# A change to a kernel

A Trainium2 kernel in raw Bass. Each change is traced through the code before it is run; then its result is given, and at the end why.

## The inputs

From the reference program:

~~~python
D_MODEL = 1024
BATCH = 1
SEQ = 512
DEPTH = 1
HEAD_DIM = 64
N_HEADS_NSA = 8
N_KV_NSA = 2
GROUP_NSA = N_HEADS_NSA // N_KV_NSA
N_HEADS_DIL = 8
ROPE_THETA = 500000.0
ROPE_DIM = HEAD_DIM // 4
CMP_BLOCK = 32
CMP_STRIDE = 16
CMP_HIDDEN = 256
SLC_BLOCK = 64
SLC_TOPK = 16
WIN_NSA = 512
DIL_CONFIGS = ((128, 1), (512, 4), (2048, 16))
BAND_BLOCK = 128
SLC_CHUNK = 64
N_EXPERTS = 32
TOP_K = 4
D_FF = D_MODEL
SWIGLU_LIMIT = 7.0
SWIGLU_ALPHA = 1.702
RMS_EPS = 1e-6
NEG_INF = -1e30
FORCE_SCORE = 1e9
Q_NSA = N_HEADS_NSA * HEAD_DIM
KV_NSA = N_KV_NSA * HEAD_DIM
Q_DIL = N_HEADS_DIL * HEAD_DIM
MIX_WIDTH = Q_NSA + Q_DIL
IN_WIDTHS = (Q_NSA, KV_NSA, KV_NSA, KV_NSA, KV_NSA, KV_NSA, KV_NSA, 3 * N_HEADS_NSA, Q_DIL, Q_DIL, Q_DIL)
IN_WIDTH = sum(IN_WIDTHS)
IN_SPLITS = tuple(int(s) for s in np.cumsum(IN_WIDTHS)[:-1])
SCALE = HEAD_DIM ** -0.5
kernel_name = "hybrid_nsa_dilated_moe_layer"
_drawn_inputs = setup_inputs
def setup_inputs(seed: int = 0) -> dict:
    key = jax.random.key(seed)
    ks = jax.random.split(key, 26)
    f32 = jnp.float32
    L = DEPTH
    def nrm(k, shape, scale):
        return jax.random.normal(k, shape, f32) * scale
    def gain(k, shape):
        return 1.0 + 0.05 * jax.random.normal(k, shape, f32)
    start = jax.random.randint(ks[2], (BATCH, 1), 0, 2048, jnp.int32)
    return {
        "x": nrm(ks[0], (BATCH, SEQ, D_MODEL), 1.0),
        "c": nrm(ks[1], (BATCH, D_MODEL), 1.0),
        "positions": start + jnp.arange(SEQ, dtype=jnp.int32)[None, :],
        "w_ada": nrm(ks[3], (L, D_MODEL, 6 * D_MODEL), D_MODEL ** -0.5),
        "b_ada": nrm(ks[4], (L, 6 * D_MODEL), 0.02),
        "g_pre_mix": gain(ks[5], (L, D_MODEL)),
        "g_post_mix": gain(ks[6], (L, D_MODEL)),
        "g_pre_ffn": gain(ks[7], (L, D_MODEL)),
        "g_post_ffn": gain(ks[8], (L, D_MODEL)),
        "w_in": nrm(ks[9], (L, D_MODEL, IN_WIDTH), D_MODEL ** -0.5),
        "cmp_pos": nrm(ks[10], (L, CMP_BLOCK, HEAD_DIM), 0.1),
        "w_cmp_k1": nrm(ks[11], (L, CMP_BLOCK * HEAD_DIM, CMP_HIDDEN), (CMP_BLOCK * HEAD_DIM) ** -0.5),
        "w_cmp_k2": nrm(ks[12], (L, CMP_HIDDEN, HEAD_DIM), CMP_HIDDEN ** -0.5),
        "w_cmp_v1": nrm(ks[13], (L, CMP_BLOCK * HEAD_DIM, CMP_HIDDEN), (CMP_BLOCK * HEAD_DIM) ** -0.5),
        "w_cmp_v2": nrm(ks[14], (L, CMP_HIDDEN, HEAD_DIM), CMP_HIDDEN ** -0.5),
        "g_out_nsa": gain(ks[15], (L, Q_NSA)),
        "g_out_dil": gain(ks[16], (L, Q_DIL)),
        "w_o": nrm(ks[17], (L, MIX_WIDTH, D_MODEL), MIX_WIDTH ** -0.5),
        "w_router": nrm(ks[18], (L, D_MODEL, N_EXPERTS), D_MODEL ** -0.5),
        "b_router": nrm(ks[19], (L, N_EXPERTS), 0.01),
        "w_up": nrm(ks[20], (L, N_EXPERTS, D_MODEL, 2 * D_FF), D_MODEL ** -0.5),
        "b_up": nrm(ks[21], (L, N_EXPERTS, 2 * D_FF), 0.02),
        "w_down": nrm(ks[22], (L, N_EXPERTS, D_FF, D_MODEL), D_FF ** -0.5),
        "b_down": nrm(ks[23], (L, N_EXPERTS, D_MODEL), 0.02),
    }
def setup_inputs(seed=0):
    import zlib
    import numpy as np
    out = dict(_drawn_inputs(seed))
    spreads = {}
    factors = {'b_up': 6.024, 'b_down': 8.0}
    for name, (base, spread) in spreads.items():
        noise = np.random.default_rng([zlib.crc32(name.encode()), seed]).standard_normal(out[name].shape)
        drawn = base * np.exp(spread * noise) if base else spread * noise
        out[name] = __import__('jax').numpy.asarray(drawn.astype(out[name].dtype))
    for name, factor in factors.items():
        out[name] = (out[name] * factor).astype(out[name].dtype)
    return out
~~~

## The kernel

This version passes the check below. Parts that the changes do not touch are left out, as marked.

~~~python
from contextlib import ExitStack
import numpy as np
import concourse.bass as bass
from concourse import mybir
ALU = mybir.AluOpType
ACT = mybir.ActivationFunctionType
AX = mybir.AxisListType
F32 = mybir.dt.float32
BF16 = mybir.dt.bfloat16
I32 = mybir.dt.int32
U32 = mybir.dt.uint32
P = 128
SEQ = 512
D = 1024
NT = SEQ // P
KT = D // P
HD = 64
N_EXP = 32
# ... lines 19 to 22 left out
SLOTS = 32
# ... lines 24 to 29 left out
C_ID, C_QUART, C_KEEP = 0, 128, 130
C_TRI, C_MB, C_MULT, C_CM, C_CV, C_US, C_INVF, C_SEL4 = 130, 258, 770, 1282, 1410, 1538, 1666, 1674
C_PCOL, C_TOK, C_KEYC, C_THIRD, C_ORD, C_KEYR, C_I96, C_ALL = 1675, 1676, 1677, 1678, 1679, 1680, 1712, 1812
# ... lines 33 to 35 left out
    for at, rank in enumerate(turn):
# ... lines 37 to 46 left out
        mult = (dist >= 0) * ((dist <= 128).astype(int) + (dist % 4 == 0) + (dist % 16 == 0))
# ... lines 48 to 68 left out
def hybrid_layer(nc, a, out):
    x_d, c_d, pos_d = a["x"][0], a["c"], a["positions"]
# ... lines 71 to 76 left out
    consts = nc.inline_tensor(shape_constants(), name="shape_table").ap()
    xn2_d = nc.dram_tensor("xn2_rows", (4 * SEQ, D // 4), F32).ap()
    x2_d = nc.dram_tensor("x2_rows", (SEQ, D), F32).ap()
    y_d = nc.dram_tensor("slot_rows", (MAX_CH * SLOTS, D), F32).ap()
    bias_d = nc.dram_tensor("bias_parts", (N_EXP, 36, D // 4), BF16).ap()
    gbf_d = nc.dram_tensor("gain_row", (1, D), F32).ap()
    with ExitStack() as ctx:
        W_ALL = 53200
        arena = ctx.enter_context(nc.sbuf_tensor("arena", [P, W_ALL], F32))
        ps = ctx.enter_context(nc.psum_tensor("ps", [P, 8, 512], F32))
        def sem(name):
            return ctx.enter_context(nc.semaphore(name))
        def take(at, *shape, parts=P, dt=F32):
            n = int(np.prod(shape))
            v = arena[0:parts, at:at + (n if dt in (F32, I32, U32) else n // 2)]
            if dt != F32:
                v = v.bitcast(dt)
            if len(shape) > 1:
                names = "abcd"[:len(shape)]
                v = v.rearrange(f"p ({' '.join(names)}) -> p {' '.join(names)}",
                                **{k: s for k, s in zip(names[1:], shape[1:])})
            return v
        def bc(ap, axis, n):
            v = ap.unsqueeze(axis)
            shape = list(v.shape)
            shape[axis] = n
            return v.broadcast_to(shape)
        tiles = [[take((6 * par + n) * TILE, *((2, 2 * D) if n < 4 else (4, D))) for n in range(6)]
                 for par in range(2)]
        PRE_AT, KEEP_AT = 10 * TILE, 12 * TILE
# ... lines 107 to 113 stand in the diff
        kc = take(26624, 4, SEQ)
# ... lines 115 to 132 stand in the diff
            n = int(np.prod(shape))
            v = take(cur[0], *shape, parts=parts, dt=dt)
# ... lines 135 to 137 left out
        ident = ck[:, C_ID:C_ID + P]
# ... lines 139 to 155 left out
        kcT, vc4 = put(2, 2, 32), put(2, HD)
        sc8, cvec, ctmp = put(3, 4, 8), put(KT), put(3, KT)
# ... lines 158 to 160 left out
        cf = put(C_ALL - C_KEEP)
        def const(at, n):
            return cf[:, at - C_KEEP:at - C_KEEP + n]
        identb, trib, usb, onesb = [put(P, dt=BF16) for _ in range(4)]
        ordb, expb = put(32, dt=BF16), put(2, dt=BF16)
        mb_b = put(512, dt=BF16)
        cm_b = put(P, dt=BF16)
# ... lines 168 to 173 left out
        vt, modc, posT, vp = put(88), put(48), put(16), put(3, KT)
        ab1 = put(16)
        posi, posf = put(NT, dt=I32), put(NT)
        ang, trig, rk = put(NT, 8), put(2, NT, 8), put(2, NT, 8)
        brow = put(32)
        st, orstd = put(6, 8), put(8)
# ... lines 180 to 185 left out
        mrow = pbuf[:, 2:4, :]
# ... lines 187 to 206 left out
        picked = take(R_AT + 1856, NT, MAX_CH, parts=32, dt=BF16)
        xn2 = yrows
# ... lines 209 to 220 stand in the diff
            (kind, m), slot = RING[n]
            v = ring[slot]
            if kind == "c1":
# ... lines 224 to 233 left out
        pair_last = {pair_end(pr) - 1: pr for pr in range(8)}
# ... lines 235 to 241 stand in the diff
        vt_ps, vt_sb, row_sb, modc_ps, modc_sb = [sem(n) for n in ("vt_ps", "vt_sb", "row_sb", "modc_ps", "modc_sb")]
        chain = sem("dve_chain")
        silu_e, silu_ready, trig_in, trig_ready = [sem(n) for n in ("silu_e", "silu_ready", "trig_in", "trig_ready")]
        sumsq, ms_ready, root_ready = [sem(n) for n in ("sumsq", "ms_ready", "root_ready")]
        xn_ready, tile_tr, ev_dve, ev_act = [sem(n) for n in ("xn_ready", "tile_tr", "ev_dve", "ev_act")]
        pj_ps, pj_ev, roped, tg_ps, tg_ev, ab_ready = [
            sem(n) for n in ("pj_ps", "pj_ev", "roped", "tg_ps", "tg_ev", "ab_ready")]
        blk_ready, blk_zero, hid_u, gel_in, gel_out, hid_ready, hid_tr, hid_sb, cv_ps, cv_sb = [
            sem(n) for n in ("blk_ready", "blk_zero", "hid_u", "gel_in", "gel_out", "hid_ready", "hid_tr",
                             "hid_sb", "cv_ps", "cv_sb")]
        sc_ps, sc_in, sc_exp, pc_ready, pc_tr, pc_sb = [
            sem(n) for n in ("sc_ps", "sc_in", "sc_exp", "pc_ready", "pc_tr", "pc_sb")]
# ... lines 254 to 282 left out
        PJ = {n: NT * n for n in range(6)}
        GROUPS = [("qraw", j) for j in range(4)] + [("qrot", j) for j in range(4)] + \
                 [("dup", j) for j in range(6)] + [("kwin", j) for j in range(2)] + \
                 [("qdil", j) for j in range(4)] + [("kdil", j) for j in range(4)]
        at_group = {g: n for n, g in enumerate(GROUPS)}
        NORM_X, NORM_O, NORM_Y, NORM_H = range(4)
        SQ_BEFORE = [0, 4, 4, 12, 16]
        ORD, NCH, FIRST = 0, 32, 64
        TILE_H, TILE_2 = 0, 8
        BCONST = 12
# ... lines 293 to 318 stand in the diff
                               "wo": (wo_ps, 2 * NT * (m + 1))}[kind]
                sp.wait_ge(done, count)
            for n, ((kind, m), slot) in enumerate(RING):
                if before_in_slot(n):
                    slot_used(before_in_slot(n)[-1])
                if kind == "ada":
                    src = w_ada[:, :, m * 512:(m + 1) * 512]
                elif kind == "in":
                    src = w_in[:, :, IN_COLS[m][0]:IN_COLS[m][1]]
                elif kind == "c1":
                    src = w_c1[0]
# ... lines 330 to 336 stand in the diff
                    sp.dma_start(w2v[:, :, :], a["w_cmp_v2"][0].rearrange("(j p) d -> p j d", p=P)).then_inc(w2_in, 16)
                    sp.dma_start(wr[:, :, :], a["w_router"][0].rearrange("(p k) e -> p k e", p=P)).then_inc(wr_in, 16)
# ... lines 339 to 346 stand in the diff
            def load_tile(n, par, e):
                part = w_up[n] if n < 4 else w_dn[n - 4]
                src = part[:, bass.ds(e, 1)] if not isinstance(e, int) else part[:, e:e + 1]
                sp.dma_start(take((6 * par + n) * TILE, TILE), src.rearrange("p e n -> p (e n)"))\
                  .then_inc(tile_in[par][n], 16)
            def load_bias(b4, e):
                src = bias_d[bass.ds(e, 1)] if not isinstance(e, int) else bias_d[e:e + 1]
                sp.dma_start(biasw[0:36, b4, :], src.rearrange("e r n -> (e r) n")).then_inc(biasw_in[b4], 16)
            sp.wait_ge(bconst, BCONST)
# ... lines 356 to 368 left out
            for i in range(NT):
                sp.wait_ge(x2_ready, i + 1)
                sp.dma_start(x2_d[i * P:(i + 1) * P, :], xs[:, i, :]).then_inc(x2_out, 16)
            for i in range(NT):
                sp.wait_ge(xn_ready, NT + i + 1)
                sp.dma_start(xn2_d[4 * i * P:4 * (i + 1) * P, :].rearrange("(p h) n -> p (h n)", h=4), xn2[:, i, :])\
                  .then_inc(xn2_out, 16)
            sp.wait_ge(tile_tr, 16)
# ... lines 377 to 379 left out
            load_tile(1, 1, 1)
# ... lines 381 to 387 stand in the diff
            sp.wait_ge(idx_ready, 1)
# ... lines 389 to 412 left out
            sp.dma_start(gbf_fin, gbf_d.broadcast_to([P, D])).then_inc(x2_back, 16)
# ... lines 414 to 418 left out
                sp.dma_start(out[i * P:(i + 1) * P, :], yg[i][2]).then_inc(out_done, 16)
# ... lines 420 to 432 stand in the diff
                pool.tensor_copy(dst, const(at, n)).then_inc(bconst, 1)
# ... lines 434 to 455 stand in the diff
                    dst = osq[:, pr // 4 * 4, :]
                    pool.wait_ge(o_sq, pr + 1)
                    pool.tensor_tensor(dst, dst, osq[:, pr, :], ALU.add).then_inc(sq_added, 1)
# ... lines 459 to 506 left out
        def _(act_e):
            def root(norm):
                act_e.wait_ge(ms_ready, norm + 1)
                act_e.activation(st[:, 2, :], st[:, 1, :], ACT.Sqrt).then_inc(root_ready, 1)
# ... lines 511 to 513 left out
            def square(src, col, before):
                act_e.activation(junk, src, ACT.Square, accum_out=st[:, 0, col:col + 1]).then_inc(sumsq, 1)
# ... lines 516 to 532 stand in the diff
            def proj_evac(n):
# ... lines 534 to 540 stand in the diff
                        if i == 0 and n == 3:
                            act_e.wait_ge(tg_ps, at_group[("qrot", 3)] + 1)
                        if i == 0 and n == 4:
                            act_e.wait_ge(tg_ps, at_group[("kwin", 1)] + 1)
                        act_e.activation(stage[1 if n == 4 else 0][:, i, :], b, ACT.Copy).then_inc(pj_ev, 1)
                    elif n == 1:
                        if i == 0:
                            act_e.wait_ge(bias_split, 5)
# ... lines 549 to 656 left out
        def _(v):
            links = [0]
            def link(ins):
                links[0] += 1
                ins.then_inc(chain, 1)
                v.wait_ge(chain, links[0])
            def rstd(norm, n, width):
                ss, ms, rt_, r, t = [st[:, row, 0:n] for row in range(5)]
                v.wait_ge(sumsq, SQ_BEFORE[norm + 1])
                if norm == NORM_Y:
                    link(v.tensor_tensor(ss, ss, st[:, 0, n:2 * n], ALU.add))
                v.tensor_scalar(ms, ss, 1.0 / width, EPS, ALU.mult, ALU.add).then_inc(ms_ready, 1)
                v.wait_ge(root_ready, norm + 1)
                link(v.reciprocal(r, rt_))
                link(v.tensor_tensor(t, r, r, ALU.mult))
                link(v.tensor_tensor(t, t, ms, ALU.mult))
                link(v.tensor_scalar(t, t, -0.5, 1.5, ALU.mult, ALU.add))
                link(v.tensor_tensor(r, r, t, ALU.mult))
            link(v.memset(kcT, 0.0))
            link(v.memset(st[:, :, :], 1.0))
            v.wait_ge(silu_e, 1)
            link(v.tensor_scalar(ctmp[:, 1, :], ctmp[:, 0, :], 1.0, None, ALU.add))
# ... lines 679 to 686 stand in the diff
            C3 = 2.0 * np.pi - C1 - C2
            for w, quarter in ((0, 0.0), (1, 0.25)):
                k = rk[:, w]
# ... lines 690 to 697 left out
                if w == 0:
# ... lines 699 to 734 stand in the diff
                cos, sin = bc(trig[:, 1], 2, heads_n), bc(trig[:, 0], 2, heads_n)
                tb = [rope_t[:, m, 0:NT * heads_n * 8].rearrange("p (i h d) -> p i h d", i=NT, h=heads_n)
                      for m in range(4)]
                for dst, src, w in ((0, x1, cos), (1, x2, sin), (2, x2, cos), (3, x1, sin)):
                    ins = v.tensor_tensor(tb[dst], src, w, ALU.mult)
                link(ins)
                v.tensor_tensor(x1, tb[0], tb[1], ALU.subtract)
                v.tensor_tensor(x2, tb[2], tb[3], ALU.add).then_inc(roped, 1)
                v.wait_ge(roped, n)
            def group_evac(g):
                kind, j = GROUPS[g]
                v.wait_ge(tg_ps, g + 1)
                b = ps[:, 4 + g % 4, :]
                if kind in ("qraw", "qrot", "qdil"):
                    dst = {"qraw": qraw, "qrot": qrot, "qdil": qdil}[kind][:, j, :]
# ... lines 750 to 756 stand in the diff
                    dst = kslc[:, j - 4, :] if kind == "dup" else kwin[:, j, :] if kind == "kwin" else kdil[:, j, :]
                    v.tensor_copy(dst, b).then_inc(tg_ev, 1)
            def heads_of(buf):
                return buf.rearrange("p i (h d) -> p i h d", d=HD)
            def gain_rows(m, half, n):
                if n:
                    v.wait_ge(diag_ps, n)
                for q in range(4):
                    kt = 4 * half + q
                    col = (16, 40)[m] + kt
                    ins = v.tensor_scalar(diag[:, q, :], ident, modc[:, col:col + 1], None, ALU.mult)
                ins.then_inc(diag_ready, 1)
                v.wait_ge(diag_ps, n + 1)
                v.tensor_copy((gbm, gbf)[m][:, half * 512:(half + 1) * 512], ps[:, 2, :]).then_inc(gb_sb, 1)
                v.wait_ge(gb_sb, n + 1)
            for n in range(4, 8):
                ada_rows(n)
            for g in range(0, 4):
                group_evac(g)
# ... lines 776 to 781 stand in the diff
            v.wait_ge(blk_zero, 1)
            v.wait_ge(vt_sb, 1)
            for q in range(4):
                src = bass.AP(kc.tensor, kc.offset + q * SEQ, [[kc.ap[0][0], P], [2, 16], [16, 31]])
                ins = v.tensor_tensor(blk[:, :, q, 0:31], src, bc(posT, 2, 31), ALU.add)
# ... lines 787 to 800 stand in the diff
            v.tensor_tensor(modc[:, 16:24], ps[:, 3, 16:24], vt[:, 16:24], ALU.add)
            v.tensor_tensor(modc[:, 24:40].rearrange("p (z j) -> p z j", z=2), mp, vp[:, 0:2], ALU.add)
            v.tensor_tensor(modc[:, 40:48], ps[:, 3, 40:48], vt[:, 40:48], ALU.add).then_inc(modc_sb, 1)
            v.wait_ge(modc_sb, 2)
            link(v.scalar_tensor_tensor(out=ab2[:, 0:8], in0=modc[:, 32:40], scalar=1.0, in1=vp[:, 2],
                                        op0=ALU.add, op1=ALU.mult))
# ... lines 807 to 818 stand in the diff
            link(v.tensor_tensor(gel_t, gel_u, gel_u, ALU.mult))
            link(v.tensor_scalar(gel_t, gel_t, 0.044715, 1.0, ALU.mult, ALU.add))
            v.tensor_tensor(gel_t, gel_t, gel_u, ALU.mult).then_inc(gel_in, 1)
# ... lines 822 to 824 left out
            v.tensor_tensor(gel_u, gel_u, gel_e, ALU.mult).then_inc(hid_ready, 1)
# ... lines 826 to 828 left out
            for g in range(2):
                src = bc(hps[:, :, 64 + 32 * g:96 + 32 * g], 2, 4)
                ins = v.tensor_copy(hidv[:, :, g], src)
            ins.then_inc(hid_sb, 1)
            v.wait_ge(cv_ps, 1)
            for u in range(2):
# ... lines 835 to 850 stand in the diff
                v.wait_ge(qk_done, u + 1)
# ... lines 852 to 885 left out
            def compressed_probs():
                v.wait_ge(sc_exp, 1)
                link(v.tensor_reduce(l32, p_view, AX.X, ALU.add))
                link(v.reciprocal(l32, l32))
                link(v.tensor_tensor(sc8[:, 2], sc8[:, 1], sg4[:, :, :, 0], ALU.mult))
                link(v.tensor_tensor(p_view, p_view, bc(g32, 2, 32), ALU.mult))
                valid = const(C_CV, P).rearrange("p (i c) -> p i c", c=32)
                p4 = p_cmp.rearrange("p i (h c) -> p i h c", c=32)
                v.tensor_tensor(p4, p4, bc(valid, 2, 8), ALU.mult).then_inc(pc_ready, 1)
            def compressed_evac(g):
# ... lines 896 to 906 stand in the diff
                if u in (1, 2):
# ... lines 908 to 1017 left out
            BASE = links[0]
            PER = 5
# ... lines 1020 to 1077 left out
                    .then_inc(scaled_y, 1)
            v.wait_ge(scaled_y, NT)
# ... lines 1080 to 1086 stand in the diff
            pe.wait_ge(silu_ready, 1)
            def arrived(item):
                n = at_ring[item]
                pe.wait_ge(ring_in[RING[n][1]], 16 * (len(before_in_slot(n)) + 1))
                return ring_view(n)
            def ada(n):
                w = arrived(("ada", n))
                if n:
                    pe.wait_ge(row_sb, n)
                for j in range(KT):
                    g = j % 4
                    ins = pe.matmul(ps[32 * g:32 * g + 32, 2, :], silu_c[:, j, :], w[:, j, :],
                                    start=(j < 4), stop=(j >= 4))
                ins.then_inc(ada_ps, 1)
            def ada_t(n):
                pe.wait_ge(row_sb, n + 1)
                if 6 <= n < 10:
                    at, rows = (24, 32)[n // 8], slice(64 * (n % 2), 64 * (n % 2) + 64)
                    for j in range(KT):
                        ins = pe.matmul(ps[rows, 3, at + j:at + j + 1], mrow[:, n % 2, j:512:KT], const(C_SEL4, 1),
                                        start=True, stop=True)
                else:
                    for q in range(4):
# ... lines 1110 to 1132 stand in the diff
                w = arrived(("in", n))
                width = IN_COLS[n][1] - IN_COLS[n][0]
                for i in range(NT):
                    t = PJ[n] + i
                    if t >= 2:
                        pe.wait_ge(pj_ev, t - 1)
                    for kt in range(KT):
                        ins = pe.matmul(ps[:, t % 2, 0:width], hT[:, kt, i * P:(i + 1) * P], w[:, kt, :],
                                        start=(kt == 0), stop=(kt == KT - 1))
                    ins.then_inc(pj_ps, 1)
                    if i in between:
                        between[i]()
            def with_ada(n):
                def second():
                    ada_t(n)
                    ada(n + 1)
                return {0: lambda: ada(n), 1: second, 2: lambda: ada_t(n + 1)}
# ... lines 1150 to 1164 left out
            def gain_product(n, bank_free):
                pe.wait_ge(diag_ready, n + 1)
                pe.wait_ge(*bank_free)
                for q in range(4):
                    ins = pe.matmul(ps[:, 2, q * P:(q + 1) * P], ones_f, diag[:, q, :], start=True, stop=True)
                ins.then_inc(diag_ps, 1)
# ... lines 1171 to 1199 left out
            project(0, with_ada(4))
# ... lines 1201 to 1238 stand in the diff
                w = P * (i + 1)
# ... lines 1240 to 1242 left out
                for h in range(2):
                    rows = slice(HD * h, HD * h + HD)
# ... lines 1245 to 1276 left out
            def pv(u):
# ... lines 1278 to 1283 left out
                if ty == N_WIN and i == 0:
                    pe.wait_ge(pc_sb, 2)
                    for h in range(2):
                        r = 32 * (pr % 2 * 2 + h)
                        ins = pe.matmul(ps[64 * h:64 * h + 64, bank, :], vc4[r:r + 32, pr // 2, :],
                                        pcT[r:r + 32, pr // 2].rearrange("p i q -> p (i q)"), start=False, stop=False,
                                        skip_group_check=True)
# ... lines 1291 to 1293 left out
                for kb in range(i + 1):
                    for h in range(2):
# ... lines 1296 to 1299 left out
                        ins = pe.matmul(ps[64 * h:64 * h + 64, bank, i * P:(i + 1) * P], val,
# ... lines 1301 to 1311 stand in the diff
                if u in (1, 2):
# ... lines 1313 to 1448 left out
~~~

## The check

Each version is built for the chip and then run in the instruction-level simulator with its race detector on. The run must end, and the outputs must be finite and agree with the reference within bounds. A version can fail by a data race, a semaphore race, a deadlock, NaN or inf, wrong values, a read of memory that it has not written, or a refusal by the build. The simulator fills memory that was never written with NaN and refuses most reads of bytes that still belong to an earlier tile.

## Change 1, to the kernel above

~~~diff
--- before.py
+++ after.py
@@ -107,7 +107,7 @@
         stage = [take(0, NT, 512), take(2048, NT, 512)]
         xn = take(0, NT, D)
         kdup = take(4096, NT, 6, 2, HD)
-        ring = [take(8192, 4096), take(12288, 4096)]
+        ring = [take(8192, 4096), take(12288, 4096), take(20480, 4096)]
         qraw, qrot, qdil, kdil = [take(16384 + 2048 * n, 4, SEQ) for n in range(4)]
         kslc, kwin = take(24576, 2, SEQ), take(25600, 2, SEQ)
         yrows = take(26624, NT, D)
@@ -115,18 +115,18 @@
         blk = take(30720, 16, 4, 32)
         hT = take(32768, KT, SEQ)
         xs = take(36864, NT, D)
-        gel_u, gel_t, gel_e = take(0, 256), take(256, 256), take(512, 256)
-        hidT, hidv = take(768, 2, P), take(1024, 2, 2, 4, 32)
-        p_cmp = take(2048, NT, 256)
+        gel_u, gel_t, gel_e = take(26624, 256), take(26880, 256), take(27136, 256)
+        hidT, hidv = take(27392, 2, P), take(27648, 2, 2, 4, 32)
+        p_cmp = take(16384, NT, 256)
         osq = take(4096, KT, SEQ)
         ygain = [take(24576, 2, D), take(30720, 2, D)]
         probs = take(26624, 4, 2, SEQ)
         oT = hT
-        pcT = take(3072, 2, NT, P)
+        pcT = take(17408, 2, NT, P)
         w2k, w2v = take(7168, 2, 2, HD), take(7424, 2, HD)
         wv_half = [take(28672, 8, 256), take(4096, 8, 256)]
-        bias_f = take(4096, 3 * D, parts=32)
-        bias_b = take(26624, 3, 3 * D, parts=32, dt=BF16)
+        bias_f = take(4096, 3 * D // 4)
+        bias_b = take(26624, 3, 3 * D // 4, dt=BF16)
         gbf = take(6144, D)
         cur = [KEEP_AT]
         def put(*shape, parts=P, dt=F32):
@@ -209,12 +209,10 @@
         yg = [[take((TOP_K * i + k) * D, D) for k in range(TOP_K)] for i in range(NT)]
         x2fin = take(4 * TILE, NT, D)
         gbf_fin, fin_junk = take(5 * TILE, D), take(5 * TILE + D, D)
-        RING = [(("ada", n), n % 2) for n in range(4)] + [(("in", 0), 0)] + \
-               [(i, 1) for i in (("ada", 4), ("ada", 5), ("in", 1))] + \
-               [(i, 0) for i in (("ada", 6), ("ada", 7), ("in", 2))] + [(("in", 3), 1)] + \
-               [(i, 0) for i in (("ada", 8), ("ada", 9), ("in", 4))] + \
-               [(i, 1) for i in (("ada", 10), ("ada", 11), ("in", 5))] + \
-               [(("c1", 0), 0), (("wo", 0), 0), (("wo", 1), 1)]
+        RING = [(("ada", 0), 0), (("ada", 1), 1), (("ada", 2), 2), (("ada", 3), 0), (("in", 0), 1), (("ada", 4), 2),
+                (("ada", 5), 0), (("in", 1), 2), (("ada", 6), 0), (("ada", 7), 1), (("in", 2), 0), (("ada", 8), 1),
+                (("ada", 9), 2), (("in", 3), 1), (("ada", 10), 0), (("ada", 11), 2), (("in", 4), 0), (("c1", 0), 2),
+                (("in", 5), 1), (("wo", 0), 0), (("wo", 1), 1)]
         at_ring = {item: n for n, (item, slot) in enumerate(RING)}
         IN_COLS = [(0, 512), (512, 1024), (1024, 1304), (1304, 1816), (1816, 2328), (2328, 2840)]
         def ring_view(n):
@@ -235,7 +233,7 @@
         consts_in, x_in, vec_in, c_in, pos_in, w2_in, bias_in, wr_in, wv_in = [
             sem(n) for n in ("consts_in", "x_in", "vec_in", "c_in", "pos_in", "w2_in", "bias_in", "wr_in",
                                "wv_in")]
-        ring_in = [sem("ring_in0"), sem("ring_in1")]
+        ring_in = [sem("ring_in0"), sem("ring_in1"), sem("ring_in2")]
         ada_ps, gb_sb = [sem(n) for n in ("ada_ps", "gb_sb")]
         row_turn = sem("row_turn")
         bconst, repl_ready, bias_split, bias_out = [sem(n) for n in ("bconst", "repl_ready", "bias_split", "bias_out")]
@@ -293,26 +291,27 @@
         block = ctx.enter_context(nc.Block())
         @block.sync
         def _(sp):
+            sp.dma_start(cvec[:, :], c_d.rearrange("a (p j) -> (a p) j", j=KT)).then_inc(c_in, 16)
             sp.dma_start(ck, consts[:, 0:C_KEEP]).then_inc(consts_in, 16)
-            sp.dma_start(cf, consts[:, C_KEEP:C_ALL]).then_inc(consts_in, 16)
-            sp.dma_start(cvec[:, :], c_d.rearrange("a (p j) -> (a p) j", j=KT)).then_inc(c_in, 16)
             vecs = [("b_ada", 48), ("g_pre_mix", 8), ("g_post_mix", 8), ("g_pre_ffn", 8), ("g_post_ffn", 8),
                     ("g_out_nsa", 4), ("g_out_dil", 4)]
             row = 0
             for name, n in vecs:
                 sp.dma_start(vr[row:row + n, :], a[name].rearrange("l (r q) -> (l r) q", q=P)).then_inc(vec_in, 16)
                 row += n
-            by_place = a["b_ada"][:, 3 * D:5 * D].rearrange("l (z p j) -> p (l z) j", z=2, p=P)
-            sp.dma_start(vp[:, 0:2, :], by_place, allow_slow_non_contiguous=True).then_inc(wr_in, 16)
-            sp.dma_start(vp[:, 2, :], a["g_pre_ffn"].rearrange("l (p j) -> p (l j)", p=P),
-                         allow_slow_non_contiguous=True).then_inc(wr_in, 16)
             sp.dma_start(cposr, a["cmp_pos"][0].rearrange("(m s) d -> m (s d)", s=2)).then_inc(vec_in, 16)
-            for i in range(NT):
-                sp.dma_start(xs[:, i, :], x_d[i * P:(i + 1) * P, :]).then_inc(x_in, 16)
-                if i == 0:
-                    sp.dma_start(posi[:, :], pos_d.rearrange("a (i p) -> p (a i)", p=P),
-                                 allow_slow_non_contiguous=True).then_inc(pos_in, 16)
-                    sp.dma_start(brow[:, :], a["b_router"].broadcast_to([P, 32])).then_inc(wr_in, 16)
+            def load_x():
+                sp.dma_start(cf, consts[:, C_KEEP:C_ALL]).then_inc(x_in, 16)
+                for i in range(NT):
+                    sp.dma_start(xs[:, i, :], x_d[i * P:(i + 1) * P, :]).then_inc(x_in, 16)
+                sp.dma_start(posi[:, :], pos_d.rearrange("a (i p) -> p (a i)", p=P),
+                             allow_slow_non_contiguous=True).then_inc(pos_in, 16)
+            def load_rows():
+                by_place = a["b_ada"][:, 3 * D:5 * D].rearrange("l (z p j) -> p (l z) j", z=2, p=P)
+                sp.dma_start(vp[:, 0:2, :], by_place, allow_slow_non_contiguous=True).then_inc(wr_in, 16)
+                sp.dma_start(vp[:, 2, :], a["g_pre_ffn"].rearrange("l (p j) -> p (l j)", p=P),
+                             allow_slow_non_contiguous=True).then_inc(wr_in, 16)
+                sp.dma_start(brow[:, :], a["b_router"].broadcast_to([P, 32])).then_inc(wr_in, 16)
             def slot_used(n):
                 kind, m = RING[n][0]
                 done, count = {"ada": (ada_ps, m + 1), "in": (pj_ps, NT * (m + 1)), "c1": (hid_u, 1),
@@ -330,7 +329,10 @@
                 else:
                     src = w_o[:, :, m * 512:(m + 1) * 512]
                 sp.dma_start(ring_view(n), src).then_inc(ring_in[slot], 16)
+                if (kind, m) == ("ada", 1):
+                    load_x()
                 if (kind, m) == ("in", 1):
+                    load_rows()
                     for dup in range(2):
                         sp.dma_start(w2k[:, :, dup, :], a["w_cmp_k2"][0].rearrange("(j p) d -> p j d", p=P))\
                           .then_inc(w2_in, 16)
@@ -339,8 +341,8 @@
                 if (kind, m) == ("in", 5):
                     sp.wait_ge(gb_sb, 2)
                     sp.dma_start(gbf_d, gbf[0:1, :]).then_inc(gbf_out, 16)
-                if (kind, m) == ("in", 3):
-                    sp.wait_ge(bias_out, 144)
+                if (kind, m) == ("ada", 11):
+                    sp.wait_ge(bias_out, 96)
                     sp.dma_start(wv_half[0], w_c1[1][:, 0:8, :]).then_inc(wv_in, 16)
                     sp.wait_ge(tg_ps, at_group[("dup", 5)] + 1)
                     sp.dma_start(wv_half[1], w_c1[1][:, 8:16, :]).then_inc(wv_in, 16)
@@ -381,7 +383,7 @@
             sp.wait_ge(logit_ps, 1)
             load_tile(2, 1, 1)
             load_tile(3, 1, 1)
-            sp.wait_ge(bias_out, 144)
+            sp.wait_ge(bias_out, 96)
             sp.wait_ge(bconst, BCONST)
             load_bias(0, 0)
             load_bias(1, 1)
@@ -420,13 +422,29 @@
             sp.wait_ge(out_done, 16 * NT)
         @block.gpsimd
         def _(pool):
-            pool.dma_start(bias_f[:, 0:2 * D], a["b_up"][0]).then_inc(bias_in, 16)
-            pool.dma_start(bias_f[:, 2 * D:3 * D], a["b_down"][0]).then_inc(bias_in, 16)
+            pool.dma_start(bias_f[:, 0:512], a["b_up"][0].rearrange("e (h n) -> (e h) n", h=4)).then_inc(bias_in, 16)
+            pool.dma_start(bias_f[:, 512:768], a["b_down"][0].rearrange("e (h n) -> (e h) n", h=4)).then_inc(bias_in, 16)
             pool.memset(onesb, 1.0).then_inc(bconst, 1)
             pool.memset(ones_f, 1.0).then_inc(bconst, 1)
             pool.memset(biasw, 0.0).then_inc(bconst, 1)
             pool.memset(zero, 0.0).then_inc(bconst, 1)
-            pool.wait_ge(consts_in, 32)
+            pool.wait_ge(bias_in, 32)
+            for part in range(3):
+                split = bias_b[:, part, :]
+                pool.tensor_copy(split, bias_f).then_inc(bias_split, 1)
+                pool.wait_ge(bias_split, 2 * part + 1)
+                if part < 2:
+                    pool.tensor_tensor(bias_f, bias_f, split, ALU.subtract).then_inc(bias_split, 1)
+                    pool.wait_ge(bias_split, 2 * part + 2)
+            for part in range(3):
+                up_rows = bass.AP(bias_d.tensor, bias_d.offset + part * 256,
+                                  [[36 * 256, N_EXP], [6 * 256, 4], [3 * 256, 2], [1, 256]])
+                down_rows = bass.AP(bias_d.tensor, bias_d.offset + (24 + part) * 256,
+                                    [[36 * 256, N_EXP], [3 * 256, 4], [1, 256]])
+                pool.dma_start(up_rows, bias_b[:, part, 0:512]).then_inc(bias_out, 16)
+                pool.dma_start(down_rows, bias_b[:, part, 512:768]).then_inc(bias_out, 16)
+            pool.wait_ge(x_in, 16 * NT + 16)
+            pool.wait_ge(consts_in, 16)
             pool.tensor_copy(identb, ident).then_inc(bconst, 1)
             for dst, at, n in ((trib, C_TRI, P), (usb, C_US, P), (mb_b, C_MB, 512), (cm_b, C_CM, P),
                                (expb[:, 0:1], C_PCOL, 1)):
@@ -434,22 +452,7 @@
             pool.tensor_copy(ordb, const(C_ORD, 1).broadcast_to([P, 32])).then_inc(bconst, 1)
             pool.tensor_scalar(bsel.rearrange("p y g s -> p (y g) s"), bc(const(C_I96, 12), 2, SLOTS),
                                const(C_THIRD, 1), None, ALU.is_equal).then_inc(bconst, 1)
-            pool.wait_ge(bias_in, 32)
-            whole = bias_f.rearrange("e (z g c) -> e z g c", z=3, g=4)
-            for part in range(3):
-                split = bias_b[:, part, :].rearrange("e (g z c) -> e z g c", g=4, z=3)
-                pool.tensor_copy(split, whole).then_inc(bias_split, 1)
-                pool.wait_ge(bias_split, 2 * part + 1)
-                if part < 2:
-                    pool.tensor_tensor(whole, whole, split, ALU.subtract)\
-                        .then_inc(bias_split, 1)
-                    pool.wait_ge(bias_split, 2 * part + 2)
-            rows = bias_d.rearrange("e (z g s) n -> s z e g n", z=3, g=4)
-            for part in range(3):
-                wide = bias_b[:, part, :].rearrange("e (g z c) -> e z g c", g=4, z=3)
-                for z in range(3):
-                    pool.dma_start(rows[part, z], wide[:, z]).then_inc(bias_out, 16)
-            pool.wait_ge(bias_out, 144)
+            pool.wait_ge(bias_out, 96)
             pool.memset(blk[:, :, :, 31:32], 0.0).then_inc(blk_zero, 1)
             def add_squares(pr):
                 if pr % 4:
@@ -516,17 +519,17 @@
                 act_e.wait_ge(sumsq, before + 1)
             act_e.wait_ge(c_in, 16)
             act_e.activation(ctmp[:, 0, :], cvec, ACT.Exp, scale=-1.0).then_inc(silu_e, 1)
-            act_e.wait_ge(trig_in, 1)
-            act_e.activation(trig, rk, ACT.Sin).then_inc(trig_ready, 1)
-            act_e.wait_ge(x_in, 16 * NT)
+            act_e.wait_ge(x_in, 16 * NT + 16)
             for i in range(NT):
                 act_e.activation(xn[:, i, :], xs[:, i, :], ACT.Square, accum_out=st[:, 0, i:i + 1])\
                     .then_inc(sumsq, 1)
             root(NORM_X)
+            act_e.wait_ge(trig_in, 1)
+            act_e.activation(trig, rk, ACT.Sin).then_inc(trig_ready, 1)
             def tile_evac(base, dst, ab):
                 for kt in range(1, KT, 2):
                     act_e.wait_ge(tile_tr, base + kt + 1)
-                    act_e.activation(dst[:, kt, :], ps[:, kt % 4, :], ACT.Identity, bias=ab[1][:, kt:kt + 1] if ab[1]
+                    act_e.activation(dst[:, kt, :], ps[:, (0 if base else 4) + kt % 4, :], ACT.Identity, bias=ab[1][:, kt:kt + 1] if ab[1]
                                      is not None else 0.0, scale=ab[0][:, kt:kt + 1]).then_inc(ev_act, 1)
             act_e.wait_ge(ab_ready, 1)
             tile_evac(TILE_H, hT, (ab1[:, 0:8], ab1[:, 8:16]))
@@ -534,7 +537,7 @@
                 for i in range(NT):
                     t = PJ[n] + i
                     b = ps[:, t % 2, :]
-                    if n == 5:
+                    if n == 4:
                         gelu(i)
                     act_e.wait_ge(pj_ps, t + 1)
                     if n == 0 or n == 3 or n == 4:
@@ -679,8 +682,40 @@
             link(v.reciprocal(ctmp[:, 2, :], ctmp[:, 1, :]))
             link(v.tensor_tensor(cvec, cvec, ctmp[:, 2, :], ALU.mult))
             v.tensor_copy(silu_c, bc(cvec, 2, 32)).then_inc(silu_ready, 1)
+            v.wait_ge(vt_ps, 1)
+            link(v.tensor_copy(vt, ps[:, 7, 0:88]))
+            v.tensor_copy(posT, ps[:, 7, 128:144]).then_inc(vt_sb, 1)
+            def ada_rows(n):
+                v.wait_ge(ada_ps, n + 1)
+                if n >= 2:
+                    v.wait_ge(modc_ps, n - 1)
+                v.tensor_copy(mrow[:, n % 2, :], ps[:, 2, :]).then_inc(row_sb, 1)
+            def ada_cols(lo, hi):
+                v.wait_ge(modc_ps, hi)
+                v.tensor_tensor(modc[:, 4 * lo:4 * hi], ps[:, 3, 4 * lo:4 * hi], vt[:, 4 * lo:4 * hi], ALU.add)\
+                    .then_inc(modc_sb, 1)
+            ada_rows(0)
+            ada_rows(1)
+            v.wait_ge(x_in, 16 * NT + 16)
+            rstd(NORM_X, 4, D)
+            for i in range(NT):
+                v.tensor_scalar(xn[:, i, :], xs[:, i, :], st[:, 3, i:i + 1], None, ALU.mult).then_inc(xn_ready, 1)
+            ada_rows(2)
+            ada_rows(3)
+            ada_cols(0, 4)
+            v.wait_ge(modc_sb, 1)
+            link(v.scalar_tensor_tensor(out=ab1[:, 0:8], in0=modc[:, 8:16], scalar=1.0, in1=vt[:, 48:56],
+                                        op0=ALU.add, op1=ALU.mult))
+            v.tensor_copy(ab1[:, 8:16], modc[:, 0:8]).then_inc(ab_ready, 1)
+            v.wait_ge(ab_ready, 1)
+            def tile_evac(base, dst, ab):
+                for kt in range(0, KT, 2):
+                    v.wait_ge(tile_tr, base + kt + 1)
+                    v.tensor_scalar(dst[:, kt, :], ps[:, (0 if base else 4) + kt % 4, :], ab[0][:, kt:kt + 1],
+                                    ab[1][:, kt:kt + 1] if ab[1] is not None else None, ALU.mult,
+                                    ALU.add if ab[1] is not None else ALU.bypass).then_inc(ev_dve, 1)
+            tile_evac(TILE_H, hT, (ab1[:, 0:8], ab1[:, 8:16]))
             v.wait_ge(pos_in, 16)
-            v.wait_ge(consts_in, 32)
             link(v.tensor_copy(posf, posi))
             link(v.tensor_tensor(ang, bc(posf, 2, 8), bc(const(C_INVF, 8), 1, NT), ALU.mult))
             C1, C2 = 6.28125, 0.00193500518798828125
@@ -699,36 +734,6 @@
                     link(ins)
                 else:
                     ins.then_inc(trig_in, 1)
-            v.wait_ge(vt_ps, 1)
-            link(v.tensor_copy(vt, ps[:, 7, 0:88]))
-            v.tensor_copy(posT, ps[:, 7, 128:144]).then_inc(vt_sb, 1)
-            rstd(NORM_X, 4, D)
-            for i in range(NT):
-                v.tensor_scalar(xn[:, i, :], xs[:, i, :], st[:, 3, i:i + 1], None, ALU.mult).then_inc(xn_ready, 1)
-            def ada_rows(n):
-                v.wait_ge(ada_ps, n + 1)
-                if n >= 2:
-                    v.wait_ge(modc_ps, n - 1)
-                v.tensor_copy(mrow[:, n % 2, :], ps[:, 2, :]).then_inc(row_sb, 1)
-            def ada_cols(lo, hi):
-                v.wait_ge(modc_ps, hi)
-                v.tensor_tensor(modc[:, 4 * lo:4 * hi], ps[:, 3, 4 * lo:4 * hi], vt[:, 4 * lo:4 * hi], ALU.add)\
-                    .then_inc(modc_sb, 1)
-            for n in range(4):
-                ada_rows(n)
-            ada_cols(0, 4)
-            v.wait_ge(modc_sb, 1)
-            link(v.scalar_tensor_tensor(out=ab1[:, 0:8], in0=modc[:, 8:16], scalar=1.0, in1=vt[:, 48:56],
-                                        op0=ALU.add, op1=ALU.mult))
-            v.tensor_copy(ab1[:, 8:16], modc[:, 0:8]).then_inc(ab_ready, 1)
-            v.wait_ge(ab_ready, 1)
-            def tile_evac(base, dst, ab):
-                for kt in range(0, KT, 2):
-                    v.wait_ge(tile_tr, base + kt + 1)
-                    v.tensor_scalar(dst[:, kt, :], ps[:, kt % 4, :], ab[0][:, kt:kt + 1],
-                                    ab[1][:, kt:kt + 1] if ab[1] is not None else None, ALU.mult,
-                                    ALU.add if ab[1] is not None else ALU.bypass).then_inc(ev_dve, 1)
-            tile_evac(TILE_H, hT, (ab1[:, 0:8], ab1[:, 8:16]))
             v.wait_ge(trig_ready, 1)
             def rope(view, n, heads_n):
                 x1, x2 = view[:, :, :, 0:8], view[:, :, :, 8:16]
@@ -750,7 +755,7 @@
                     v.tensor_scalar(dst, b, HD ** -0.5, None, ALU.mult).then_inc(tg_ev, 1)
                 elif kind == "dup" and j < 4:
                     if j == 0:
-                        v.wait_ge(bias_out, 144)
+                        v.wait_ge(bias_out, 96)
                     v.tensor_copy(kc[0:HD, j, :], b[0:HD, :])
                     v.tensor_copy(kc[HD:P, j, 0:SEQ - 1], b[HD:P, 1:SEQ]).then_inc(tg_ev, 1)
                 else:
@@ -776,6 +781,8 @@
             rope(heads_of(stage[0]), 1, 8)
             v.wait_ge(pj_ev, PJ[1] + NT)
             rope(kdup[:, :, 4:6].rearrange("p i g u d -> p i (g u) d"), 2, 4)
+            for n in range(8, 10):
+                ada_rows(n)
             for g in range(4, 14):
                 group_evac(g)
             v.wait_ge(tg_ev, 14)
@@ -787,14 +794,12 @@
             ins.then_inc(blk_ready, 1)
             v.wait_ge(pj_ev, PJ[2] + NT)
             rope(heads_of(stage[1][:, :, 0:256]), 3, 4)
-            for n in range(8, 10):
+            for n in range(10, 12):
                 ada_rows(n)
             for g in range(14, 16):
                 group_evac(g)
             v.wait_ge(pj_ev, PJ[3] + NT)
             rope(heads_of(stage[0]), 4, 8)
-            for n in range(10, 12):
-                ada_rows(n)
             v.wait_ge(wr_in, 64)
             v.wait_ge(modc_ps, 12)
             mp = ps[:, 3, 24:40].rearrange("p (z j) -> p z j", z=2)
@@ -807,12 +812,8 @@
             v.tensor_copy(ab2[:, 8:16], modc[:, 24:32]).then_inc(ab_ready, 1)
             link(v.tensor_tensor(modc[:, 16:24], modc[:, 16:24], vt[:, 56:64], ALU.mult))
             link(v.tensor_tensor(modc[:, 40:48], modc[:, 40:48], vt[:, 72:80], ALU.mult))
-            for g in range(16, 20):
-                group_evac(g)
             for half in range(2):
                 gain_rows(1, half, half)
-            v.wait_ge(pj_ev, PJ[4] + NT)
-            rope(heads_of(stage[1]), 5, 8)
             link(v.tensor_scalar(sg, sg, 1.0, None, ALU.add))
             link(v.reciprocal(sg, sg))
             v.wait_ge(gel_in, 1)
@@ -835,16 +836,20 @@
                 rows = slice(64 * u, 64 * u + 64)
                 v.tensor_copy(kcT[rows, :, u, :], ps[rows, 3, 0:64].rearrange("p (g c) -> p g c", g=2))
             v.tensor_copy(vc4, ps[:, 3, 64:192].rearrange("p (g d) -> p g d", g=2)).then_inc(cv_sb, 1)
-            for g in range(20, 24):
+            for g in range(16, 20):
                 group_evac(g)
-            for half in range(2):
-                gain_rows(0, half, 2 + half)
+            v.wait_ge(pj_ev, PJ[4] + NT)
+            rope(heads_of(stage[1]), 5, 8)
             v.wait_ge(sc_ps, 1)
             s_view = ps[:, 4:6, :].rearrange("p b (i h c) -> p (b i h) c", h=8, c=32)
             p_view = p_cmp.rearrange("p i (h c) -> p (i h) c", c=32)
             m32, l32, g32 = [sc8[:, m].rearrange("p i h -> p (i h)") for m in range(3)]
             link(v.tensor_reduce(m32, s_view, AX.X, ALU.max, negate=True))
             v.tensor_tensor(p_view, s_view, bc(m32, 2, 32), ALU.add).then_inc(sc_in, 1)
+            for g in range(20, 24):
+                group_evac(g)
+            for half in range(2):
+                gain_rows(0, half, 2 + half)
             def row_max(u):
                 w = P * (units[u][2] + 1)
                 b = u % 2 * 2
@@ -896,11 +901,11 @@
                 v.wait_ge(pc_tr, g + 1)
                 v.tensor_copy(pcT[:, g], ps[:, 7, :].rearrange("p (i q) -> p i q", i=NT)).then_inc(pc_sb, 1)
             sg4 = sg.rearrange("p i (h t) -> p i h t", t=3)
+            compressed_probs()
             row_max(0)
             row_max(1)
             sums(0)
             row_max(2)
-            compressed_probs()
             sums(1)
             for u in range(UNITS):
                 pt_evac(u)
@@ -1080,7 +1085,7 @@
             v.tensor_tensor(yg[3][2], yg[3][1], x2fin[:, 3, :], ALU.add).then_inc(fin_dve, 1)
         @block.tensor
         def _(pe):
-            pe.wait_ge(consts_in, 32)
+            pe.wait_ge(consts_in, 16)
             pe.wait_ge(vec_in, 16 * 8)
             pe.transpose(ps[:, 7, 0:88], vr, ident[0:88, 0:88])
             pe.transpose(ps[:, 7, 128:144], cposr, ident[0:16, 0:16]).then_inc(vt_ps, 1)
@@ -1110,23 +1115,26 @@
                         ins = pe.matmul(ps[:, 3, 4 * n + q:4 * n + q + 1], mrow[:, n % 2, q * P:(q + 1) * P],
                                         const(C_SEL4, 1), start=True, stop=True)
                 ins.then_inc(modc_ps, 1)
-            for n in range(4):
-                ada(n)
-                if n:
-                    ada_t(n - 1)
-            ada_t(3)
-            def turn_tiles(base, src, ready, count, strided=False):
-                for kt in range(KT):
+            def turn_tiles(base, src, ready, count, strided=False, part=range(KT)):
+                for kt in part:
                     if kt >= 4:
                         pe.wait_ge((ev_dve, ev_act)[kt % 2], (base + kt - 4) // 2 + 1)
                     for i in range(NT):
                         if kt == 0:
                             pe.wait_ge(ready, count(i))
                         cols = slice(kt, D, KT) if strided else slice(kt * P, (kt + 1) * P)
-                        ins = pe.transpose(ps[:, kt % 4, i * P:(i + 1) * P], src[:, i, cols], ident)
+                        ins = pe.transpose(ps[:, (0 if base else 4) + kt % 4, i * P:(i + 1) * P], src[:, i, cols], ident)
                     ins.then_inc(tile_tr, 1)
-            pe.wait_ge(modc_sb, 1)
-            turn_tiles(TILE_H, xn, xn_ready, lambda i: i + 1)
+            for n in range(4):
+                ada(n)
+                if n == 0:
+                    pe.wait_ge(vt_sb, 1)
+                else:
+                    ada_t(n - 1)
+                if n == 2:
+                    turn_tiles(TILE_H, xn, xn_ready, lambda i: i + 1, part=range(4))
+            ada_t(3)
+            turn_tiles(TILE_H, xn, xn_ready, lambda i: i + 1, part=range(4, KT))
             pe.wait_ge(ev_dve, 4)
             pe.wait_ge(ev_act, 4)
             def project(n, between):
@@ -1201,38 +1209,37 @@
             project(1, with_ada(6))
             pe.wait_ge(pj_ev, PJ[0] + NT)
             turn_groups(0, 4)
-            project(2, {})
+            project(2, with_ada(8))
             pe.wait_ge(roped, 1)
             turn_groups(4, 8)
             pe.wait_ge(roped, 2)
             turn_groups(8, 14)
-            project(3, with_ada(8))
+            project(3, with_ada(10))
             pe.wait_ge(roped, 3)
             turn_groups(14, 16)
-            project(4, with_ada(10))
+            project(4, {0: lambda: gain_product(0, (row_sb, 12)), 1: hidden, 2: hidden_turned, 3: compressed})
             pe.wait_ge(roped, 4)
             turn_groups(16, 20)
-            project(5, {0: lambda: gain_product(0, (row_sb, 12)), 1: hidden, 2: hidden_turned, 3: compressed})
+            def compressed_scores():
+                pe.wait_ge(cv_sb, 1)
+                pe.wait_ge(bconst, BCONST)
+                pe.wait_ge(tg_ev, at_group[("qdil", 3)] + 1)
+                for i in range(NT):
+                    rhs = bc(cm_b[:, 32 * i:32 * (i + 1)], 1, 8)
+                    pe.matmul(ps[:, 4 + i // 2, (i % 2) * 256:(i % 2 + 1) * 256], identb, rhs, start=(i % 2 == 0),
+                              stop=False, skip_group_check=True)
+                for pair in range(4):
+                    for i in range(NT):
+                        at = (i % 2) * 256 + pair * 64
+                        ins = pe.matmul(ps[:, 4 + i // 2, at:at + 64], qraw[:, pair, i * P:(i + 1) * P],
+                                        kcT[:, pair // 2].rearrange("p u c -> p (u c)"), start=False, stop=(pair == 3),
+                                        skip_group_check=True)
+                ins.then_inc(sc_ps, 1)
+            project(5, {0: compressed_scores})
             pe.wait_ge(roped, 5)
+            pe.wait_ge(sc_in, 1)
             turn_groups(20, 24)
             gain_product(2, (gb_sb, 2))
-            pe.wait_ge(cv_sb, 1)
-            pe.wait_ge(bconst, BCONST)
-            pe.wait_ge(tg_ev, len(GROUPS))
-            for i in range(NT):
-                rhs = bc(cm_b[:, 32 * i:32 * (i + 1)], 1, 8)
-                pe.matmul(ps[:, 4 + i // 2, (i % 2) * 256:(i % 2 + 1) * 256], identb, rhs, start=(i % 2 == 0),
-                          stop=False, skip_group_check=True)
-            for pair in range(4):
-                for i in range(NT):
-                    at = (i % 2) * 256 + pair * 64
-                    ins = pe.matmul(ps[:, 4 + i // 2, at:at + 64], qraw[:, pair, i * P:(i + 1) * P],
-                                    kcT[:, pair // 2].rearrange("p u c -> p (u c)"), start=False, stop=(pair == 3),
-                                    skip_group_check=True)
-                if pair == 1:
-                    gain_product(3, (gb_sb, 3))
-            ins.then_inc(sc_ps, 1)
-            pe.wait_ge(gb_sb, 4)
             pe.wait_ge(pj_ev, 4 * 6)
             def qk(u):
                 ty, pr, i = units[u]
@@ -1301,11 +1308,13 @@
                                         pT[:, u % 2, h, kb * P:(kb + 1) * P], start=first,
                                         stop=(ty != N_SLC and kb == i), skip_group_check=True)
                 ins.then_inc(pv_done, 1)
-            for u in range(3):
-                qk(u)
+            qk(0)
+            gain_product(3, (gb_sb, 3))
+            pe.wait_ge(tg_ev, len(GROUPS))
+            pe.wait_ge(gb_sb, 4)
+            qk(1)
+            qk(2)
             for u in range(UNITS):
-                if u == 0:
-                    pe.wait_ge(sc_in, 1)
                 turn(u)
                 if u:
                     pv(u - 1)
~~~

### Trace

1. The hunks, in order.
- Arena: a third ring slot at 20480..24576. `gel_*`, `hidT`, `hidv` move to 26624..28160. `p_cmp` and `pcT` move to 16384..18432. `bias_f` and `bias_b` become 128 partitions wide and 768 columns long.
- `RING` is reordered over three slots, and `ring_in2` is added.
- sync loads: `cvec` goes first. `cf` moves from `consts_in` to `x_in` and is issued in `load_x()` after the ("ada", 1) load. `vp` and `brow` move into `load_rows()`. The `wv_half` trigger moves to ("ada", 11). The `bias_out` total goes from 144 to 96.
- gpsimd: the bias split comes before the constant copies, with six output DMAs.
- scalar: `x_in` target 80, Sin after the root, banks 4..7 for the first tile turn, gelu in projection 4.
- vector: ada rows and the norm come before the rope angles. Ada 8..11 come one projection earlier. Groups 16..23 and the compressed softmax are reordered.
- tensor: `consts_in` target 16, `turn_tiles` split in two, compressed scores inside project(5), first `qk` calls reordered.

2. Ring slots by hand. Slot 0 holds ada0, ada3, ada5, ada6, in2, ada10, in4, wo0. Slot 1 holds ada1, in0, ada7, ada8, in3, in5, wo1. Slot 2 holds ada2, ada4, in1, ada9, ada11, c1. `slot_used` waits for the previous item of that slot.
First trips: ada3 waits for `ada_ps` 1, in0 for `ada_ps` 2, ada4 for `ada_ps` 3.
Middle trip: in2 waits for `ada_ps` 7, met at tile 0 of project(1). ada8 waits for `ada_ps` 8, and ada9 for `pj_ps` 8. Project(2) then has everything it consumes.
Last trips: in5 waits for `pj_ps` 16, wo1 for `pj_ps` 24. No item waits on one that is consumed later.

3. Does the sync queue block after ("ada", 11)? It waits for `tg_ps` 14, which `turn_groups(8, 14)` gives after project(2). That point needs only in2, ada8 and ada9, all issued earlier. Project(3) uses in3, ada10 and ada11, also issued before the wait. On the vector side `ada_rows(8)` and `ada_rows(9)` stand after rope 2, which needs `pj_ev` 8, while the PE is inside project(2). `ada_t(9)` waits for `row_sb` 10 and gets it. No cycle in the printed lines.

4. Ring slot 2 lies over `qdil` (20480..22528) and `kdil` (22528..24576). The last slot 2 item is c1. Groups 16..19 are evacuated after `v.wait_ge(cv_ps, 1)`, which the PE reaches after `hidden`, `hidden_turned` and `compressed`. The evacuation therefore follows c1's readers. The body of `hidden` is left out.

5. `p_cmp` and `pcT` over `qraw`: the printed reader of `qraw` after its evacuation is `compressed_scores`, whose last matmul gives `sc_ps`. The vector engine waits for `sc_ps` 1 before it writes `p_view`. `gel_*` lies over `kc`. The blk adds read `kc`, and `blk_ready` leads through the PE's hidden product to the gelu. The lines holding the wait for `hid_u` are left out.

6. Bias: `bias_split` runs 1,2,3,4,5, matching the scalar wait of 5 before `kdup` covers 4096. `bias_out` receives 3 × 2 × 16 = 96, matching every new wait. `up_rows` covers 32·4·2·256 = 65536 elements, equal to 128·512. `down_rows` covers 32·4·256 = 32768, equal to 128·256. `kc` is written after 96, so the move off `bias_b` (26624..27776) is ordered.

7. Bank 7 holds `vt` when the first turn uses banks 4..7. `pe.wait_ge(vt_sb, 1)` stands after `ada(0)`, and the turn begins at n == 2. That closes it. The first ev waits still cover kt 4..7, and later groups use banks 4..7 after `ev_dve` 4 and `ev_act` 4.

8. Who orders the readers of `cf`? `const(at, n)` returns `cf[:, at - C_KEEP:...]`, so each `const` at 130 or above comes from the DMA that now reads `sp.dma_start(cf, ...).then_inc(x_in, 16)`. Total on `x_in`: 16 + 4·16 = 80.
- gpsimd waits for `x_in` 80 before `const` copies: closed.
- vector reads `const(C_INVF, 8)` after `v.wait_ge(x_in, 16 * NT + 16)`: closed.
- tensor reads `const(C_SEL4, 1)` in `ada_t`, with C_SEL4 = 1674, column 1544 of `cf`. The old PE program began with `pe.wait_ge(consts_in, 32)`, which covered both constant loads. The new one begins with `pe.wait_ge(consts_in, 16)`, which covers `ck` only.

9. Does another wait cover that read indirectly? The PE order for the first trips is:
- n = 0: `silu_ready` 1, ring slot 0 at 16, `ada(0)`, `vt_sb` 1.
- n = 1: ring slot 1 at 16, `row_sb` 1, `ada(1)`, then `ada_t(0)` with `row_sb` 1, then matmuls reading `const(C_SEL4, 1)`.
`silu_ready` depends on `silu_e`, hence `c_in`. `vt_sb` depends on `vt_ps`, hence `vec_in` 128 and `consts_in` 16. `row_sb` 1 comes from `ada_rows(0)`, which stands before the vector engine's `x_in` wait and needs only `ada_ps` 1. None descends from `x_in`.

10. Does the ("ada", 1) load's arrival imply that `cf` has landed? `load_x()` is called after that load is issued, so `cf` is the later DMA. The Trainium skill (DMA: Bandwidth & Descriptors) says completion is not FIFO per issuing engine and only the full semaphore count shows a DMA's data landed. Nothing orders the write of `cf` before `ada_t(0)`.
`ada_t(1)` at n = 2 waits for `row_sb` 2, from `ada_rows(1)`, also before the vector `x_in` wait, but `ada(2)` ahead of it waits for ring slot 2 at 16, whose load sync issues after `cf` on the same 16 engines. From `turn_tiles` at n == 2, through `xn_ready`, the PE is also behind `x_in` 80. So `ada_t(2)` onward is safe, and so is `compressed_scores`, which also waits for `bconst`.

11. What shows? The `cf` DMA writes the SEL4 column while PE matmuls read it with no ordering: a race between a DMA and an engine on SBUF. If the DMA is late in time, the same read meets unwritten NaN bytes. `cf` is about 0.86 MB issued right behind the 2 MB ada1 load, while `ada(1)` takes eight 512-column fp32 matmuls after ada1 lands. The bytes may well be there in time, but the ordering is absent on every schedule.

12. The remaining new counts (`x_in` 80, `bias_out` 96, `wr_in` 64, moved banks) close. The one unclosed access is the PE read of `cf` in `ada_t(0)`. The forecast is a data race on the constant table, reported early in the run. An unwritten read is the second possibility if the load arrives late.

Verdict before the run: it fails with a data race (chance of passing: 5 in 100).

### Result

The version failed with a data race.

~~~text
RaceCondition: Single-core race (core 0)
READ(arena) without proper synchronization with prior op WRITE(arena) that updates x_in to 16, but this READ only waited on x_in >= 0. The prior op is SDMA packets on HWDGE queue of SP (qSPDynamicHW) engines 0,1,2,3,4,5,6,7,8,9,10,11,12,13,14,15 (#12 on engine 0).
Prior Instruction I-64 :  SP DMACopy out=[dt.float32@arena_set+40960:[[53200, 128], [1, 1682]]] in=[dt.float32@shape_table_set+130:[[1812, 128], [1, 1682]]] queue=qSPDynamicHW mode=Copy oob_is_err=True cce_op=AluOpType.bypass single_packet=False ant_dge_precooked=True  update:S[x_in]+=16
Current Instruction I-2741 :  PE Matmult wait:S[row_sb]>=1 out=[dt.float32@ps_set+1536:[[4096, 128], [1, 1]]] in=[dt.float32@arena_set+42504:[[53200, 128], [1, 1]], dt.float32@arena_set+45283:[[53200, 128], [1, 128]]] start_tensor_calc=True stop_tensor_calc=True tile_size=(128, 128) tile_position=(0, 0) 
~~~

## Trying a fix

Steps 8 to 10 found this fault. I-64 loads `cf` (columns 130 to 1811) under `x_in`. I-2741 in `ada_t(0)` reads 42504 = 40960 + 1544, `C_SEL4`, having waited only for `row_sb`. The full `x_in` count, 80, must precede it. Hidden behind it, ACT awaits `trig_in` before evacuating, while `trig_in` needs that evacuation.

~~~diff
--- before.py
+++ after.py
@@ -525,6 +525,4 @@
                     .then_inc(sumsq, 1)
             root(NORM_X)
-            act_e.wait_ge(trig_in, 1)
-            act_e.activation(trig, rk, ACT.Sin).then_inc(trig_ready, 1)
             def tile_evac(base, dst, ab):
                 for kt in range(1, KT, 2):
@@ -534,4 +532,6 @@
             act_e.wait_ge(ab_ready, 1)
             tile_evac(TILE_H, hT, (ab1[:, 0:8], ab1[:, 8:16]))
+            act_e.wait_ge(trig_in, 1)
+            act_e.activation(trig, rk, ACT.Sin).then_inc(trig_ready, 1)
             def proj_evac(n):
                 for i in range(NT):
@@ -1131,4 +1131,5 @@
                     pe.wait_ge(vt_sb, 1)
                 else:
+                    pe.wait_ge(x_in, 16 * NT + 16)
                     ada_t(n - 1)
                 if n == 2:
~~~

Waiting for 80 covers all five `x_in` loads, which sync issues before any ring wait, so it adds no cycle. Moving Sin frees a second one: PE's kt 5 needs `ev_act` 1, while the vector engine reaches `trig_in` only after `tile_tr` 7. Angles then follow the evacuations, and `trig_ready` still precedes rope. The remaining risk is a later race over the moved `gel_u`, `p_cmp` or ring slot 2, or in the left-out waits of `qk` and `hidden`. Chance of passing: 72 in 100.

The patched version failed with a data race.

~~~text
RaceCondition: Single-core race (core 0)
WRITE(arena) without proper synchronization with prior op WRITE(arena) which is DVE instruction #2, but this WRITE is only synchronized with DVE instructions through #0.
Prior Instruction I-1554 : DVE Memset wait:S[dve_chain]>=1 out=[dt.float32@arena_set+48531:[[53200, 128], [1, 48]]] mode=Const constant=1065353216  update:S[dve_chain]++1
Current Instruction I-886 : ACT Activation wait:S[x_in]>=80 out=[dt.float32@arena_set:[[53200, 128], [1, 1024]], dt.float32@arena_set+48531:[[53200, 128], [1, 1]]] in=[dt.float32@arena_set+36864:[[53200, 128], [1, 1024]], 0, 1, 0] func=ActivationFunctionType.Square  update:S[sumsq]++1
~~~

### A second try, on top of the first

The run shows the `cf` race of the first try gone; another fault now shows at I-886. This ACT Square waits for `x_in` 80 and writes word 48531, `st[:, 0, 0]`. The prior op, I-1554, is DVE instruction #2, the memset of `st[:, :, :]` to 1.0; ACT is synchronized with DVE only through #0. Before change 1, ACT waited for `trig_in` ahead of the squares, and the vector engine gave that after both `link` memsets. The change moved that wait behind `root(NORM_X)`, and `x_in` comes from DMAs alone. A late memset could overwrite the sums. The repair must supply a vector signal that follows the memset and needs no square. `silu_ready` does: the vector engine gives it after `link` has waited for the memset, and it needs from ACT only `silu_e`, already given. Moving `trig_in` back would restore the cycle.

~~~diff
--- before.py
+++ after.py
@@ -520,4 +520,5 @@
             act_e.wait_ge(c_in, 16)
             act_e.activation(ctmp[:, 0, :], cvec, ACT.Exp, scale=-1.0).then_inc(silu_e, 1)
+            act_e.wait_ge(silu_ready, 1)
             act_e.wait_ge(x_in, 16 * NT + 16)
             for i in range(NT):
~~~

`silu_ready` follows chain count 2, so every square's accumulator write comes after the memset. It asks only for `silu_e` and the `c_in` load, so no cycle is added, and its count stays 1. The later `st` accesses remain ordered by `sumsq`, `ms_ready` and `root_ready`. The run still stopped early, so the moved `gel_u`, `hidT`, `p_cmp` and the reordered `qk` calls are untested and may hide another race. Chance of passing: 72 in 100.

The patched version passed the check.

The run confirms that the version with all the edits passes; it was not run on a chip. Both races are cured. The second run stopped at I-886, so it did not by itself show that the `cf` race was gone; the last run does. The Sin hunk was not tested alone. The PE wait also holds `ada_t(0)` and `ada(2)` for the x rows, because `cf` shares `x_in` with them; a semaphore for `cf` alone would not. "Moving `trig_in` back would restore the cycle" is inexact: ahead of the squares it makes another, since `rstd` needs `sumsq` before the vector engine gives `trig_in`.

## Why change 1 failed

An engine may read a loaded buffer only after something shows that load complete, as a wait that descends from its full count does. The rule comes from the code and the message, and the Trainium skill's DMA page supports it. Before the change, `pe.wait_ge(consts_in, 32)` covered both constant loads for the PE.

A chip would be exposed too: the selector column could be stale, giving wrong modulation columns. How often is not run.

The second run adds a rule for engines: two writes to the same bytes from different engines must be ordered by a wait, or by a chain of waits. A DMA count such as `x_in`, whose loads sync issues before any wait, says nothing of the vector engine's progress. A wait that is moved later no longer orders the instructions that now stand ahead of it, here the squares after the memset; unless another wait does, they are unordered.

The trace in hindsight. The forecast was right, by the right cause; steps 8 to 10 decided it, and the message settles that no other wait covers `ada_t(0)`.

A second fault, a deadlock, was missed. Step 3, "No cycle in the printed lines", is false: scalar waits for `trig_in` 1 before `tile_evac`; vector gives `trig_in` only after its own `tile_evac`, which needs `tile_tr` 7; the PE's kt = 5 needs `ev_act` 1 from scalar. The ev waits do order the reuse of the banks, as step 7 says, but the one at kt = 5 is never met. The race was reported earlier and the first try already moved Sin, so this hang is read from the code and not run. The patched version lacks it.

A third fault was missed too, so step 12, "The one unclosed access is the PE read of `cf`", is false: the `accum_out` writes of scalar's squares were unordered after the vector engine's memset of `st`. The second run reported it, and the patched version orders them through `silu_ready`.

Steps 4 and 5 rested partly on left-out lines.

To carry over. When a load moves to another semaphore, list every engine that reads any slice of its buffer and find the new wait before each first read. When one engine's work is reordered, recheck the waits of the engines that exchange results with it for a cycle, and list every access that a moved wait used to order.
